# A change to a kernel

A Trainium2 kernel in raw Bass. Each change is traced through the code before it is run; then its result is given, and at the end why.

## The inputs

From the reference program:

~~~python
D_MODEL = 1024
BATCH = 1
SEQ = 512
DEPTH = 2
MEM_LEN = 256
EPS = 1e-6
ROPE_THETA = 500000.0
Q_BLOCK = 128
DIFF_HEADS = 8
DIFF_HEAD_DIM = 64
DIFF_V_DIM = 2 * DIFF_HEAD_DIM
DIFF_ROT_DIM = DIFF_HEAD_DIM // 4
DIFF_QK_WIDTH = DIFF_HEADS * 2 * DIFF_HEAD_DIM
DIFF_V_WIDTH = DIFF_HEADS * DIFF_V_DIM
DIFF_LAMBDA_STD = 0.1
MLA_HEADS = 8
MLA_Q_LORA = 512
MLA_KV_LORA = 256
MLA_NOPE_DIM = 64
MLA_ROPE_DIM = 32
MLA_V_DIM = 64
MLA_QK_DIM = MLA_NOPE_DIM + MLA_ROPE_DIM
MLA_V_WIDTH = MLA_HEADS * MLA_V_DIM
CROSS_HEADS = 4
CROSS_HEAD_DIM = 128
CROSS_WIDTH = CROSS_HEADS * CROSS_HEAD_DIM
N_BRANCHES = 3
FFN_HIDDEN = -(-8 * D_MODEL // (3 * 256)) * 256
IN_SIZES = (DIFF_QK_WIDTH, DIFF_QK_WIDTH, DIFF_V_WIDTH, MLA_Q_LORA, MLA_KV_LORA, MLA_ROPE_DIM, CROSS_WIDTH, N_BRANCHES * D_MODEL)
IN_COLS = sum(IN_SIZES)
IN_SPLIT_POINTS = tuple(sum(IN_SIZES[:j + 1]) for j in range(len(IN_SIZES) - 1))
kernel_name = "hybrid_diffattn_mla_memxattn_gated_trunk"
def setup_inputs(seed: int = 0) -> dict:
    key = jax.random.key(seed)
    ks = iter(jax.random.split(key, 32))
    def w(shape):
        return jax.random.normal(next(ks), shape, jnp.float32) * (shape[-2] ** -0.5)
    def gain(shape):
        return 1.0 + 0.02 * jax.random.normal(next(ks), shape, jnp.float32)
    x = jax.random.normal(next(ks), (BATCH, SEQ, D_MODEL), jnp.float32)
    mem = jax.random.normal(next(ks), (BATCH, MEM_LEN, D_MODEL), jnp.float32)
    offsets = jax.random.randint(next(ks), (BATCH, 1), 0, 1024, dtype=jnp.int32)
    positions = offsets + jnp.arange(SEQ, dtype=jnp.int32)[None, :]
    return {
        "x": x,
        "mem": mem,
        "positions": positions,
        "attn_norm_w": gain((DEPTH, D_MODEL)),
        "w_in": w((DEPTH, D_MODEL, IN_COLS)),
        "diff_lambda": DIFF_LAMBDA_STD * jax.random.normal(next(ks), (DEPTH, 4, DIFF_HEAD_DIM), jnp.float32),
        "diff_subln_w": gain((DEPTH, DIFF_V_DIM)),
        "w_o_diff": w((DEPTH, DIFF_V_WIDTH, D_MODEL)),
        "mla_q_norm_w": gain((DEPTH, MLA_Q_LORA)),
        "mla_w_uq": w((DEPTH, MLA_Q_LORA, MLA_HEADS * MLA_QK_DIM)),
        "mla_kv_norm_w": gain((DEPTH, MLA_KV_LORA)),
        "mla_w_ukv": w((DEPTH, MLA_KV_LORA, MLA_HEADS * (MLA_NOPE_DIM + MLA_V_DIM))),
        "w_o_mla": w((DEPTH, MLA_V_WIDTH, D_MODEL)),
        "mem_norm_w": gain((DEPTH, D_MODEL)),
        "w_mem_kv": w((DEPTH, D_MODEL, 2 * CROSS_WIDTH)),
        "w_o_cross": w((DEPTH, CROSS_WIDTH, D_MODEL)),
        "w_out": w((DEPTH, D_MODEL, D_MODEL)),
        "ffn_norm_w": gain((DEPTH, D_MODEL)),
        "w_gate_up": w((DEPTH, D_MODEL, 2 * FFN_HIDDEN)),
        "w_down": w((DEPTH, FFN_HIDDEN, D_MODEL)),
        "final_norm_w": gain((D_MODEL,)),
    }
def setup_inputs(seed=0):
    import zlib
    import numpy as np
    out = dict(_drawn_inputs(seed))
    spreads = {}
    factors = {'attn_norm_w': 2.793,
     'diff_subln_w': 4.478,
     'mla_q_norm_w': 8.0,
     'mla_kv_norm_w': 8.0,
     'mem_norm_w': 8.0,
     'ffn_norm_w': 2.901,
     'final_norm_w': 2.949}
    for name, (base, spread) in spreads.items():
        noise = np.random.default_rng([zlib.crc32(name.encode()), seed]).standard_normal(out[name].shape)
        drawn = base * np.exp(spread * noise) if base else spread * noise
        out[name] = __import__('jax').numpy.asarray(drawn.astype(out[name].dtype))
    for name, factor in factors.items():
        out[name] = (out[name] * factor).astype(out[name].dtype)
    return out
~~~

## The kernel

This version passes the check below. Parts that the changes do not touch are left out, as marked.

~~~python
import math
from contextlib import ExitStack
import numpy as np
import concourse.bass as bass
from concourse import mybir
F32 = mybir.dt.float32
F32R = mybir.dt.float32r
BF16 = mybir.dt.bfloat16
I32 = mybir.dt.int32
ACT = mybir.ActivationFunctionType
ALU = mybir.AluOpType
AX = mybir.AxisListType
P = 128
D = 1024
SEQ = 512
MEM = 256
# ... lines 17 to 19 left out
KD = D // P
NT = SEQ // P
# ... lines 22 to 30 left out
HALF = SEQ // 2
# ... lines 32 to 34 left out
CROSS_SCALE = 128 ** -0.5
C_CKV, C_XQ = 3584, 3872
T_DQ, T_DK, T_DV, T_CQ, T_XQ, T_GATE = 0, 8, 16, 24, 28, 32
MASKED = -3.0e38
LN_EXP = "natural_log_exp_and_others"
# ... lines 40 to 46 stand in the diff
CAUSAL = NT * (NT + 1) // 2 * P
G_ATTN, G_FFN, G_MEM, G_Q, G_KV, G_SUB, G_LAM, G_N = 0, 8, 16, 24, 28, 30, 31, 32
GAIN_COLS = DEPTH * G_N + KD
def q_off(t):
    return P * t * (t + 1) // 2
def k_off(j):
    return P * (NT * j - j * (j - 1) // 2)
class Tally:
    def __init__(self, sem, by, before=1, **stages):
        self.sem, self.by, self.start, total = sem, by, {}, 0
# ... lines 57 to 59 left out
        self.total, self.before = total, before
    def at(self, layer, stage, step=0, k=0):
        base, per = self.start[stage]
        return layer * self.total + step * per + (self.before + base + k)
# ... lines 64 to 68 left out
def build_trunk(nc, x, mem, x_rows, positions, w_in, w_ckv, diff_lambda, w_o_diff, mla_w_uq, mla_w_ukv, w_o_mla, w_mem_kv,
                w_o_cross, w_out, w_gate_up, w_down, gain_cols, out, table_scratch, x_scratch, gate_scratch, rstd_scratch, v_scratch, c_scratch):
    ctx = ExitStack()
    with ctx:
        def sem(name):
            return ctx.enter_context(nc.semaphore(name))
# ... lines 75 to 83 left out
        xT = here("xT", [P, KD, SEQ])
# ... lines 85 to 91 left out
        h_hi = here("h_hi", [P, KD, SEQ], F32R)
        h_lo = here("h_lo", [P, KD, SEQ], F32R)
        raw = [here(f"raw{s}", [P, KD * P]) for s in range(2)]
        w_hi = [here(f"w_hi{s}", [P, KD * P], F32R) for s in range(4)]
        w_lo = [here(f"w_lo{s}", [P, KD * P], F32R) for s in range(4)]
# ... lines 97 to 113 left out
        gains = here("gains", [P, P])
# ... lines 115 to 124 left out
        def at(name, offset, shape, dt=F32):
            return nc.alloc_sbuf_tensor_at(name, shape, dt, offset=base + offset)
# ... lines 127 to 130 left out
        mem_hi = at("mem_hi", 0, [P, KD, MEM], F32R)
# ... lines 132 to 136 left out
        memT = at("memT", 88 * KB, [P, KD, MEM])
# ... lines 138 to 141 left out
        T = 56 * KB
# ... lines 143 to 180 left out
        gate_n_raw = at("gate_n_raw", T + 5 * KB, [P, 2, SEQ])
# ... lines 182 to 185 left out
        x_ss, x_root, x_work = (at(n, 43 * KB + 64 * i, [P, NT]) for i, n in enumerate(("x_ss", "x_root", "x_work")))
# ... lines 187 to 194 left out
        x_row = at("x_row", 64 * KB, [P, NT, D])
        mem_square = at("mem_square", 24 * KB, [P, KD, MEM])
        y_out = nc.alloc_sbuf_tensor_at("y_out", [P, NT, D], F32, offset=h_at)
        proj = [bank("proj0"), bank("proj1")]
        score = [bank("score0"), bank("score1"), bank("score2")]
# ... lines 200 to 204 left out
        raw_full = [sem("raw_full0"), sem("raw_full1")]
        SLOTS = dict(N=(6, 1), C=(4, CROSS - 1), A=(5, 1), Z=(9, 1), B=(5, HEADS - 1), L=(5, 1), E=(8, 2), F=(4, 2), G=(4, FT // 2), H=(8, 4))
        slot_hi = Tally(sem("slot_hi"), "act", **SLOTS)
        assert sum(per * steps for per, steps in SLOTS.values()) % 4 == 0
        slot_lo = Tally(sem("slot_lo"), "pool", 2, **SLOTS)
        slot_done = Tally(sem("slot_done"), "pe", **SLOTS)
# ... lines 211 to 243 left out
        GATE = dict(N=(2, 1), A=(2, 1), Z=(1, 1), B=(2, HEADS - 1), L=(5, 1))
        gate_copied = Tally(sem("gate_copied"), "act", **GATE)
# ... lines 246 to 272 left out
        kv_ready = Tally(sem("kv_ready"), "ve", Z=(NT, 1))
# ... lines 274 to 284 left out
        gl_ready = Tally(sem("gl_ready"), "ve", N1=(1, 1))
        mem_loaded = Tally(sem("mem_loaded"), "act", H=(32, 1))
        memh_hi = Tally(sem("memh_hi"), "act", N1=(KD, 1))
        memh_lo = Tally(sem("memh_lo"), "ve", N1=(KD, 1))
# ... lines 289 to 293 left out
        oc_used = Tally(sem("oc_used"), "ve", E=(4, 2))
# ... lines 295 to 300 left out
        gate_used = Tally(sem("gate_used"), "ve", **HID)
        hid_ready = Tally(sem("hid_ready"), "ve", **HID)
        hid_split_hi = Tally(sem("hid_split_hi"), "act", **HID)
        hid_split = Tally(sem("hid_split"), "ve", **HID)
# ... lines 305 to 311 stand in the diff
        x_squared, x_rooted, x_root_ready, mem_squared, mem_added, mem_summed, mem_rooted, mem_sum_full, mem_rstd_done = (
            sem(n) for n in ("x_squared", "x_rooted", "x_root_ready", "mem_squared", "mem_added", "mem_summed", "mem_rooted", "mem_sum_full", "mem_rstd_done"))
        n_sum_high, n_sum_split = sem("n_sum_high"), sem("n_sum_split")
        half_done, half_added, half_squared, half_summed = (sem(n) for n in ("half_done", "half_added", "half_squared", "half_summed"))
        y_ready, y_flipped, y_copied, y_rstd, stored = (sem(n) for n in ("y_ready", "y_flipped", "y_copied", "y_rstd", "stored"))
        y_scaled = [sem("y_scaled0"), sem("y_scaled1")]
        vec_step = Tally(sem("vec_step"), "ve", N1=(4, 1), C=(2, CROSS), A=(1, 1), P=(14, 1), B=(13, HEADS - 1), L=(7, 1),
                         E=(4, 2), N2=(4, 1), G=(2, FT // 2))
        tallies = [
            sq_done, sq_added, sum_high, sum_split, slot_hi, slot_done, tile_done, uq_copied, k_nope_copied, mv_high, mv_split, mq_copied, low_copied, om_done, score_full, bias_ready,
            exp_done, prob_ready, flip_full, flip_hi, flip_read, att_full, att_read, kv_copied,
            mla_ready, diff_ready, qk_hi, qk_split, x_stored, x_loaded, mem_loaded, xq_copied, v_copied, v_flipped, v_stored, v_loaded, v_high, v_split, c_flipped, c_stored, c_loaded, c_high, c_split, gate_copied, *gate_stored, gate_n_stored,
# ... lines 324 to 329 left out
        def ring(stage, s, e=0):
            first, per = slot_done.start[stage]
            return (first + e * per + s) % 4
        def of_head(n, k):
            return ("Z", 0, (8, 0, 7)[k]) if n == 0 else ("B", n - 1, (0, 1, 3)[k])
        V, Q, K = range(3)
        def flip_of(h, k):
            return flip[k % 2]
        def half_of(h):
            return slice(64 * (h % 2), 64 * (h % 2) + 64)
        def rope_of(h):
            return slice(ROPE_M * (h % 4), ROPE_M * (h % 4) + ROPE_M)
        def start_counts(engine, by, started=()):
            for t in tallies:
                if t.by == by and t not in started:
                    engine.sem_inc(t.sem, 1)
# ... lines 346 to 357 stand in the diff
                half = ring(stage, s, step if stage == "B" else 0) % 2
                for col, src in parts:
                    sp.dma_start(raw[half][:, col:col + src.shape[1]], src).then_inc(raw_full[half], 16)
            def tiles(w, l, k0, k1, tile, width=P):
                v = w[l:l + 1, bass.ds(tile, 1), :, k0 * width:k1 * width]
                return v.rearrange("a t p c -> (a t p) c")
            def whole(w, l, tile):
                return (0, tiles(w, l, 0, 4, tile)), (4 * P, tiles(w, l, 4, 8, tile))
            def cross_slots(l, i):
                slot(l, "C", i, 0, *whole(w_in, l, i + (T_XQ + 1)))
                slot(l, "C", i, 1, *whole(w_mem_kv, l, i + 1))
                slot(l, "C", i, 2, *whole(w_mem_kv, l, i + (CROSS + 1)))
# ... lines 370 to 372 left out
            def wide(l, half):
                return (0, tiles(mla_w_ukv, l, 0, 1, half, 512)), (512, tiles(mla_w_ukv, l, 1, 2, half, 512))
            def gate(l, i):
                return whole(w_in, l, T_GATE + i)
            def store_values(l, h):
                sp.wait_ge(v_flipped.sem, v_flipped.at(l, "B", h, 1))
                sp.wait_ge(v_loaded.sem, v_loaded.at(l, "B", h))
                sp.dma_start(v_scratch[h % 2, :, :], v_turned[:, :]).then_inc(v_stored.sem, 16)
            def load_values(l, h):
                sp.wait_ge(v_stored.sem, v_stored.at(l, "B", h, 16))
                sp.wait_ge(v_split.sem, v_split.at(l, "B", h - 1))
                blocks = v_scratch[h % 2, :, :].rearrange("(a j) (t b i) -> b j t a i", a=4, t=NT, b=4)
                for b in range(4):
# ... lines 386 to 396 stand in the diff
                    load_x_row(0)
                    load_x_row(1)
# ... lines 399 to 406 stand in the diff
                for i in range(2):
                    slot(l, "A", 0, i, *gate(l, GATES_A + i))
                for s, (k, n) in enumerate(KV_ROWS):
                    slot(l, "A", 0, 2 + s, (0, tiles(w_ckv, l, k, k + n - 1, 0, KV_LORA + ROPE_M)),
                         ((n - 1) * (KV_LORA + ROPE_M), tiles(w_ckv, l, k + n - 1, k + n, 0, KV_LORA + ROPE_M)))
                slot(l, "Z", 0, 0, *whole(w_in, l, T_DQ))
                slot(l, "Z", 0, 1, *two_tiles(l, 4))
                slot(l, "Z", 0, 2, *two_tiles(l, 0))
                slot(l, "Z", 0, 3, *two_tiles(l, 2))
                slot(l, "Z", 0, 4, *gate(l, GATES_Z))
                slot(l, "Z", 0, 5, *wide(l, 0))
                slot(l, "Z", 0, 6, *wide(l, 1))
# ... lines 419 to 443 left out
                        slot(l, "E", jj, 2 * e, (0, tiles(w_o_mla, l, 0, 4, j)), (4 * P, tiles(w_o_cross, l, 0, 4, j)))
# ... lines 445 to 459 left out
            for n, t in enumerate((0, 2)):
                sp.wait_ge(y_scaled[0], n + 1)
                sp.dma_start(out[0, t * P:(t + 1) * P, :], y_out[:, t, :]).then_inc(stored, 16)
            sp.wait_ge(stored, 16 * NT)
        @block.gpsimd
        def _(pool):
# ... lines 466 to 471 left out
            for b in range(2):
                g.memset(pool_mark[:, b:b + 1], 0.0).then_inc(slot_lo.sem, 1)
# ... lines 474 to 487 left out
            g.memset(eps[:, :], EPS)
            step(g.memset(mask[:, :, :], 0.0))
            for half in range(2):
                step(g.affine_select(out=mask[:, half, :], in_=mask[:, half, :], compare_op=ALU.is_ge, fill=MASKED,
# ... lines 492 to 506 stand in the diff
                    pool.wait_ge(slot_hi.sem, r * 4 + (slot_hi.before + s + 5))
                    low(s)
        @block.tensor
        def _(pe):
            mm = nc.tensor.matmul
            start_counts(pe, "pe")
            def product(pieces):
                last = len(pieces) - 1
                for n, (o, sh, sl, mh, ml) in enumerate(pieces):
                    mm(o, sh, mh, start=n == 0, stop=False)
                    mm(o, sh, ml, start=False, stop=False)
                    ins = mm(o, sl, mh, start=False, stop=n == last)
                return ins
            def unit(l, stage, step, s, b, free, n, rhs, width=P, cols=SEQ, first=0, before=None, start=True, stop=True, w=None):
                pe.wait_ge(slot_lo.sem, slot_lo.at(l, stage, step, s + 1))
# ... lines 522 to 536 left out
            def unit_high_first(l, stage, step, s, b, free, rhs, cols=SEQ, before=None, between=None):
                pe.wait_ge(slot_hi.sem, slot_hi.at(l, stage, step, s + 1))
                pe.wait_ge(free[0].sem, free[1])
                w = ring(stage, s)
                o = (proj[b] if isinstance(b, int) else b)[:, 0:cols]
                for k in range(KD):
                    if before:
                        before(k)
                    rh, rl = rhs(k)
                    mm(o, w_hi[w][:, k * P:(k + 1) * P], rh, start=k == 0, stop=False)
                    mm(o, w_hi[w][:, k * P:(k + 1) * P], rl, start=False, stop=False)
                if between:
                    between()
                pe.wait_ge(slot_lo.sem, slot_lo.at(l, stage, step, s + 1))
                for k in range(KD):
                    ins = mm(o, w_lo[w][:, k * P:(k + 1) * P], rhs(k)[0], start=False, stop=k == KD - 1)
                return ins
            def h_rhs(k):
# ... lines 555 to 563 left out
            def causal_scores(l, h, n):
                pe.wait_ge(exp_done.sem, exp_done.at(l, "B", h, 4 * n))
                for b, group in enumerate(((3,), (2, 0), (1,))):
                    for t in group:
                        o = score[b][:, 384 * (t == 0):384 * (t == 0) + (t + 1) * P]
                        cols = slice(t * P, (t + 1) * P)
# ... lines 570 to 595 left out
            def latent_attend(l, h):
                pe.wait_ge(flip_read.sem, flip_read.at(l, "B", h, 3))
                pe.wait_ge(att_read.sem, att_read.at(l, "B", h))
                for j in range(NT):
                    cols = slice(k_off(j), k_off(j) + SEQ - j * P)
# ... lines 601 to 617 left out
            def latent_keys(l, banks):
# ... lines 619 to 621 left out
                for s, (k0, n) in enumerate(KV_ROWS):
                    w = ring("A", 2 + s)
                    pe.wait_ge(slot_lo.sem, slot_lo.at(l, "A", 0, 3 + s))
                    for t, b in enumerate(banks):
                        c = slice(t * P, (t + 1) * P)
                        for k in range(n):
                            o, m, first = b[:, 0:width], slice(k * width, (k + 1) * width), k0 + k == 0
# ... lines 629 to 656 left out
            def head(l, h):
# ... lines 658 to 660 left out
                unit(l, "B", h, 0, 0, (gate_copied, gate_copied.at(l, "B", h)) if h else (diff_ready, diff_ready.at(l, "B", 0, 2)),
                     KD, h_rhs, w=w(0)).then_inc(slot_done.sem, 1)
# ... lines 663 to 668 left out
                unit(l, "B", h, 1, 1, (ssq_read, ssq_read.at(l, "B", h)) if h else (v_copied, v_copied.at(l, "B", 0, 1)),
                     KD, h_rhs, w=w(1)).then_inc(slot_done.sem, 1)
# ... lines 671 to 681 left out
            def last_head(l, h):
                def gate(i, b, free):
                    unit(l, "L", 0, i, b, free, KD, h_rhs).then_inc(slot_done.sem, 1)
# ... lines 685 to 703 left out
                pe.wait_ge(slot_lo.sem, slot_lo.at(l, "E", jj, 2 * e + 1))
                pe.wait_ge(om_used.sem, om_used.at(l, "E", jj, e))
                pe.wait_ge(oc_used.sem, oc_used.at(l, "E", jj, e))
# ... lines 707 to 745 left out
            def project_xq(l, i):
                unit(l, "C", i, 0, 0, (kv_copied, kv_copied.at(l, "C", i + 1)), KD, h_rhs).then_inc(slot_done.sem, 1)
            def mem_rhs(k):
                return mem_hi[:, k, :], mem_lo[:, k, :]
            def project_mem(l, stage, step, s, b, free):
                unit(l, stage, step, s, b, free, KD, mem_rhs, cols=MEM).then_inc(slot_done.sem, 1)
            def project_cq(l, i):
                unit(l, "C", i, 3, 1, (kv_copied, kv_copied.at(l, "C", i + 1, 1)), KD, h_rhs).then_inc(slot_done.sem, 1)
# ... lines 754 to 762 left out
            def spread_x():
                pe.wait_ge(x_root_ready, 1)
                pe.wait_ge(ssq_read.sem, ssq_read.at(0, "N1"))
                for t in range(NT):
                    ins = mm(ssq[:, t * P:(t + 1) * P], x_root[:, t:t + 1].to_broadcast([P, P]), ident[:, :], start=True, stop=True)
                ins.then_inc(ssq_full.sem, 1)
            def spread_memory():
                pe.wait_ge(mem_rooted, 1)
                for t in range(NM):
                    ins = mm(att[:, t * P:(t + 1) * P], mem_root[:, t:t + 1].to_broadcast([P, P]), ident[:, :], start=True, stop=True)
# ... lines 773 to 804 stand in the diff
                    pe.wait_ge(pair_lo.sem, pair_lo.at(l, "A", 0, k + 1 - KD))
                unit(l, "N", 0, 0, 0, (kv_copied, kv_copied.at(l, "C")), KD, h_rhs, before=tile_split).then_inc(slot_done.sem, 1)
                unit(l, "N", 0, 1, score[1], (oc_used, oc_used.at(l, "E")), KD, h_rhs).then_inc(slot_done.sem, 1)
                pe.wait_ge(n_sum_split, 1)
                pe.wait_ge(ssq_read.sem, ssq_read.at(l, "N1"))
                mm(ssq[:, :], ones_r[:, :], q_sum_hi[:, :], start=True, stop=False)
                mm(ssq[:, :], ones_r[:, :], q_sum_lo[:, :], start=False, stop=True).then_inc(ssq_full.sem, 1)
                unit(l, "N", 0, 2, 1, (tile_ready, tile_ready.at(l, "C")), KD, h_rhs).then_inc(slot_done.sem, 1)
            def new_layer(l):
# ... lines 814 to 817 left out
                unit_high_first(l, "N", 0, 3, flip[0], (flip_read, flip_read.at(l, "N")), h_rhs).then_inc(slot_done.sem, 1)
                unit_high_first(l, "N", 0, 4, score[1], (gate_copied, gate_copied.at(l, "N", 0, 1)), mem_rhs, cols=MEM,
                                between=None if l else spread_x, before=lambda k: pe.wait_ge(memh_lo.sem, memh_lo.at(l, "N1", 0, k + 1))).then_inc(slot_done.sem, 1)
# ... lines 821 to 824 left out
            for l in range(DEPTH):
                new_layer(l)
                for i in range(CROSS - 1):
                    cross_scores(l, i)
                    if i == 0:
                        pe.wait_ge(gate_copied.sem, gate_copied.at(l, "N", 0, 2))
# ... lines 831 to 839 left out
                unit(l, "A", 0, 0, 0, (kv_copied, kv_copied.at(l, "C", CROSS)), KD, h_rhs).then_inc(slot_done.sem, 1)
# ... lines 841 to 864 left out
                for jj in range(2):
                    for e in range(4):
# ... lines 867 to 871 left out
                                pe.wait_ge(outs_split.sem, outs_split.at(l, "E", 0, SPLIT.index(k) + 1))
                        if e:
                            both(l, jj, e)
                        else:
                            unit(l, "E", jj, 2 * e, score[0], (om_used, om_used.at(l, "E", jj, e)), 4,
                                 lambda k: (outs_hi[:, 8 + k, :], outs_lo[:, 8 + k, :]), before=lambda k: split(8 + k)).then_inc(om_done.sem, 1)
                            unit(l, "E", jj, 2 * e, score[1], (oc_used, oc_used.at(l, "E", jj, e)), 4,
                                 lambda k: (outs_hi[:, 12 + k, :], outs_lo[:, 12 + k, :]), first=4 * P,
                                 before=lambda k: split(12 + k)).then_inc(slot_done.sem, 1)
# ... lines 881 to 889 left out
                                pe.wait_ge(mix_split.sem, mix_split.at(l, "E", 0, k + 1))
                        unit(l, "F", jj, e, e % 2, (tile_ready, tile_ready.at(l, "F", jj, e - 1)), KD,
                             lambda k: (mix_hi[:, k, :], mix_lo[:, k, :]), before=mixed).then_inc(slot_done.sem, 1)
                unit(l, "G", 0, 0, 0, (tile_ready, tile_ready.at(l, "F", 1, 3)), KD, h_rhs,
                     before=lambda k: pe.wait_ge(pair_lo.sem, pair_lo.at(l, "F", 0, k + 1))).then_inc(slot_done.sem, 1)
# ... lines 895 to 928 left out
            def last_down(half, c, n, k):
                w, o, cols = ring("H", 4 + c), proj[1 - half][:, 0:HALF], slice(half * HALF, (half + 1) * HALF)
# ... lines 931 to 957 left out
            for half in range(2):
                for c, n in enumerate(DOWN):
# ... lines 960 to 964 left out
                        sum_half(0)
            flip_half(1)
            sum_half(1)
        @block.scalar
# ... lines 969 to 974 stand in the diff
            def copy(out, in_):
                return sc.activation(out, in_, ACT.Copy)
            def split_ahead(l, stage, step, s, e=0):
                n = slot_hi.index(l, stage, step, s)
                act.wait_ge(slot_done.sem, slot_done.at(l, stage, step, s))
                q = s + AHEAD
                w = ring(stage, q, e)
                act.wait_ge(raw_full[w % 2], n * 16 + (AHEAD * 16 + (16 if w % 2 else 32)))
                copy(w_hi[w][:, :], raw[w % 2][:, :]).then_inc(slot_hi.sem, 1)
            def copy_gate(l, stage, step, s, b, k):
# ... lines 985 to 987 left out
                copy(gate_out[k % 2][:, :], proj[b][:, :]).then_inc(gate_copied.sem, 1)
            def store_gate(l, stage, step, k, i, first=0):
                act.wait_ge(gate_copied.sem, gate_copied.at(l, stage, step, k - first + 1))
                act.dma_start(gate_scratch[bass.ds(i, 1), :, :].rearrange("a p n -> (a p) n"), gate_out[k % 2][:, :]).then_inc(gate_stored[k % 2].sem, 16)
            def load_gates(l, jj, e):
                for g in range(3):
                    act.dma_start(gate_in[:, 3 * (e % 2) + g, :],
                                  gate_scratch[bass.ds(jj * 4 + (e + g * KD), 1), :, :].rearrange("a p n -> (a p) n")).then_inc(gate_loaded[e % 2].sem, 16)
# ... lines 996 to 1006 left out
            def flip_high(l, stage, step, k, dst, src):
                act.wait_ge(flip_full.sem, flip_full.at(l, stage, step, k + 1))
                copy(dst, src).then_inc(flip_hi.sem, 1)
# ... lines 1010 to 1146 left out
                act.wait_ge(gate_n_stored.sem, gate_n_stored.at(l, "N", 0, 32))
# ... lines 1148 to 1192 left out
            def memory_high(l, i):
                act.wait_ge(att_full.sem, att_full.at(l, "C", i))
                act.wait_ge(c_loaded.sem, c_loaded.at(l, "C", i))
                copy(v_hi[:, 0:NM, :], c_rows[:, :, :]).then_inc(c_high.sem, 1)
            def first_slot(s):
# ... lines 1198 to 1219 stand in the diff
                act.wait_ge(slot_done.sem, slot_done.at(l, "N", 0, 2 + 2 * i))
                copy(gate_n_raw[:, i, :], (score[1], flip[0])[i][:, :]).then_inc(gate_copied.sem, 1)
                store_early_gate(l, i)
            def store_early_gate(l, i):
                act.wait_ge(gate_copied.sem, gate_copied.at(l, "N", 0, i + 1))
                act.dma_start(gate_scratch[GATES_N + i, :, :], gate_n_raw[:, i, :]).then_inc(gate_n_stored.sem, 16)
# ... lines 1226 to 1230 left out
            def row_squares(rows, landed, sums, squared, t0, t1):
                for t in range(t0, t1):
                    act.wait_ge(landed[t], 16)
                    sc.activation(rows[:, t, :], rows[:, t, :], ACT.Square, scale=float(D) ** -0.5, accum_out=sums[:, t:t + 1]).then_inc(squared, 1)
            def memory_squares(k0, k1):
                for k in range(k0, k1):
                    sc.activation(mem_square[:, k, :], memT[:, k, :], ACT.Square, scale=float(D) ** -0.5).then_inc(mem_squared, 1)
# ... lines 1238 to 1255 stand in the diff
                    store_early_gate(l, 1)
                else:
                    act.wait_ge(tile_ready.sem, tile_ready.at(l, "C"))
                    act.dma_start(x_scratch[:, 6:8, :], xT[:, 6:8, :]).then_inc(x_stored.sem, 16)
                    act.wait_ge(sq_added.sem, sq_added.at(l, "C"))
                    copy(q_sum_hi[:, :], x_sum[:, :]).then_inc(n_sum_high, 1)
                    act.wait_ge(mem_loaded.sem, mem_loaded.at(l, "H"))
                    memory_tiles(l)
                    keep_gate(l, 0)
                    split_ahead(l, "N", 0, 1)
                    rms(l, "N1", 0, 0, r=rstd_x)
# ... lines 1267 to 1270 left out
                act.wait_ge(rstd_done.sem, rstd_done.at(l, "N1", 0, 1))
                if l == 0:
                    act.sem_inc(ssq_read.sem, 1)
                    act.sem_inc(rms_ready.sem, 1)
# ... lines 1275 to 1289 left out
            def later_cross(l, i, tile, first=False):
                if l:
                    tiles = bass.ds(2 * i, 2)
# ... lines 1293 to 1321 left out
                    act.wait_ge(x_stored.sem, x_stored.at(0, "N1", 0, 64))
# ... lines 1323 to 1325 left out
                act.wait_ge(rstd_stored.sem, rstd_stored.at(l, "N", 0, 16))
# ... lines 1327 to 1387 left out
                            act.wait_ge(gate_scaled.sem, gate_scaled.at(l, "E", jj, 3 * e + g + 1))
# ... lines 1389 to 1393 left out
                        act.wait_ge(mix_ready.sem, mix_ready.at(l, "E", jj, e + 1))
# ... lines 1395 to 1453 left out
            for half in range(2):
                cols, pair_t, t = slice(half * HALF, (half + 1) * HALF), slice(2 * half, 2 * half + 2), 2 * half + 1
# ... lines 1456 to 1467 left out
        def _(ve):
# ... lines 1469 to 1573 left out
            def out_qk(l, h, which, b, last=None):
                stage, step, s = of_head(h, which)
                ve.wait_ge(slot_done.sem, slot_done.at(l, stage, step, s + 1))
                last = last or (qk_split, qk_split.at(l, "B", h, 1 if which == K else 0))
# ... lines 1578 to 1586 left out
            def norm(l, stage, k0, src, gain, n, hi, lo):
                def low(k):
                    ve.wait_ge(pair_hi.sem, pair_hi.at(l, stage, 0, k0 + k + 1))
                    v.tensor_tensor(lo[:, k, :], pair[:, (k0 + k) % 2, :], hi[:, k, :].bitcast(F32), ALU.subtract).then_inc(pair_lo.sem, 1)
# ... lines 1591 to 1606 left out
                ve.wait_ge(outs_split_hi.sem, outs_split_hi.at(l, "E", 0, SPLIT.index(k) + 1))
# ... lines 1608 to 1684 left out
                ve.wait_ge(gate_loaded[b].sem, gate_loaded[b].at(l, "E", jj, 48 * (e // 2 + 1)))
# ... lines 1686 to 1708 left out
            def memory_low(l, i):
                ve.wait_ge(c_high.sem, c_high.at(l, "C", i))
                v.tensor_tensor(v_lo[:, 0:NM, :], c_rows[:, :, :], v_hi[:, 0:NM, :].bitcast(F32), ALU.subtract).then_inc(c_split.sem, 1)
# ... lines 1712 to 1714 left out
            def out_xq(l, stage, step):
                ve.wait_ge(slot_done.sem, slot_done.at(l, stage, step, 1))
                v.tensor_tensor(qT[:, :], proj[0][:, :], rstd_x[:, :], ALU.mult).then_inc(xq_copied.sem, 1)
            def out_v(l, h, b):
                stage, step, s = of_head(h, V)
                ve.wait_ge(slot_done.sem, slot_done.at(l, stage, step, s + 1))
                v.tensor_tensor(vT[:, :], proj[b][:, :], rstd_x[:, :], ALU.mult).then_inc(v_copied.sem, 1)
# ... lines 1722 to 1724 left out
            def out_cq(l, i, stage, step, s):
                ve.wait_ge(slot_done.sem, slot_done.at(l, stage, step, s + 1))
                v.tensor_tensor(one(cq_raw, i), proj[1][:, :], rstd_x[:, :], ALU.mult).then_inc(tile_ready.sem, 1)
            def out_residual(l, stage, step, k, s, b, tile, gain):
                ve.wait_ge(slot_done.sem, slot_done.at(l, stage, step, s))
                v.tensor_tensor(one(xT, tile), one(xT, tile), proj[b][:, :], ALU.add).then_inc(tile_ready.sem, 1)
                ve.wait_ge(tile_ready.sem, tile_ready.at(l, stage, step, k + 1))
                ve.wait_ge(pair_lo.sem, pair_lo.at(l, stage, step, k - 1))
                v.tensor_scalar(pair[:, k % 2, :], one(xT, tile), gains[:, bass.ds(tile + gain, 1)], None, ALU.mult).then_inc(pair_ready.sem, 1)
                ve.wait_ge(pair_hi.sem, pair_hi.at(l, stage, step, k + 1))
                v.tensor_tensor(one(h_lo, tile), pair[:, k % 2, :], one(h_hi, tile).bitcast(F32), ALU.subtract).then_inc(pair_lo.sem, 1)
# ... lines 1736 to 1738 left out
                pre[0] += 1
                ins.then_inc(pre_chain, 1)
                ve.wait_ge(pre_chain, pre[0])
            ve.wait_ge(in_gain, 16)
            for k in range(KD):
# ... lines 1744 to 1753 stand in the diff
                v.tensor_copy(pos_f[:, :], pos_i[:, :])
                for kind in range(2):
                    ins = v.tensor_tensor(freq_own[:, kind, :], freq_row[:, kind, :], ident[:, :], ALU.mult)
                now(ins)
                now(v.tensor_reduce(freq[:, :], freq_own[:, :, :], AX.X, ALU.add))
# ... lines 1759 to 1801 left out
            def new_layer(l):
                begin(l, "N1")
                def layer_gains():
                    v.tensor_copy(gl[:, :], gains[:, l * G_N:(l + 1) * G_N]).then_inc(gl_ready.sem, 1)
                    ve.wait_ge(gl_ready.sem, gl_ready.at(l, "N1", 0, 1))
                if l:
                    ve.wait_ge(n_sum_high, 1)
# ... lines 1809 to 1818 stand in the diff
                if l == 0:
                    add_memory(0, 2)
                    ve.wait_ge(x_rooted, 1)
                    newton(x_root, n=NT, work=x_work, sums=x_ss).then_inc(x_root_ready, 1)
                    add_memory(2, KD - 1)
                chain(v.memset(q_sum[:, :], 0.0))
                if l == 0:
                    ve.wait_ge(ssq_full.sem, ssq_full.at(l, "N1", 0, 1))
                    v.tensor_copy(rstd_x[:, :], ssq[:, :]).then_inc(rstd_done.sem, 1)
                else:
                    rms(l, "N1", 0)
                    newton(rstd_x).then_inc(rstd_done.sem, 1)
                ve.wait_ge(rstd_done.sem, rstd_done.at(l, "N1", 0, 1))
                out_xq(l, "N", 0)
                if l == 0:
                    ve.wait_ge(slot_done.sem, slot_done.at(l, "N", 0, 4))
                    v.tensor_copy(gate_n_raw[:, 1, :], flip[0][:, :]).then_inc(gate_copied.sem, 1)
# ... lines 1836 to 1924 left out
                        ve.wait_ge(sig_ready.sem, sig_ready.at(l, "E", jj, 3 * e + 1))
                        ve.wait_ge(om_done.sem, om_done.at(l, "E", jj, e + 1))
                        ve.wait_ge(mix_split.sem, mix_split.at(l, "E", jj, e))
                        v.tensor_tensor(mix[:, :], score[0][:, :], gates[1], ALU.mult).then_inc(om_used.sem, 1)
                        ve.wait_ge(sig_ready.sem, sig_ready.at(l, "E", jj, 3 * e + 2))
                        ve.wait_ge(slot_done.sem, slot_done.at(l, "E", jj, 2 * e + 1))
                        v.tensor_tensor(gates[2], score[1][:, :], gates[2], ALU.mult).then_inc(oc_used.sem, 1)
                        ve.wait_ge(oc_used.sem, oc_used.at(l, "E", jj, e + 1))
                        chain(v.tensor_tensor(mix[:, :], mix[:, :], gates[2], ALU.add))
                        ve.wait_ge(sig_ready.sem, sig_ready.at(l, "E", jj, 3 * e + 3))
                        ve.wait_ge(slot_done.sem, slot_done.at(l, "E", jj, 2 * e + 2))
                        v.tensor_tensor(gates[0], score[2][:, :], gates[0], ALU.mult).then_inc(od_used.sem, 1)
                        ve.wait_ge(od_used.sem, od_used.at(l, "E", jj, e + 1))
                        v.tensor_tensor(mix[:, :], mix[:, :], gates[0], ALU.add).then_inc(mix_ready.sem, 1)
                        ve.wait_ge(mix_split_hi.sem, mix_split_hi.at(l, "E", jj, e + 1))
# ... lines 1940 to 1942 left out
                ve.wait_ge(x_loaded.sem, x_loaded.at(l, "E", 0, 16))
# ... lines 1944 to 1990 left out
            for half in range(2):
                cols, t = slice(half * HALF, (half + 1) * HALF), 2 * half
# ... lines 1993 to 2014 left out
        for first, name in ((G_ATTN, "attn_norm_w"), (G_FFN, "ffn_norm_w"), (G_MEM, "mem_norm_w"), (G_Q, "mla_q_norm_w"),
                            (G_KV, "mla_kv_norm_w"), (G_SUB, "diff_subln_w")):
# ... lines 2017 to 2019 left out
    for first, rows in layout.items():
# ... lines 2021 to 2060 left out
~~~

## The check

Each version is built for the chip and then run in the instruction-level simulator with its race detector on. The run must end, and the outputs must be finite and agree with the reference within bounds. A version can fail by a data race, a semaphore race, a deadlock, NaN or inf, wrong values, a read of memory that it has not written, or a refusal by the build. The simulator fills memory that was never written with NaN and refuses most reads of bytes that still belong to an earlier tile. The race detector takes semaphore waits and drains, with what follows from them, as order. Queue order serves between TensorE's matmuls and transposes, except in the row-tile case below; on another engine it does not order a compute instruction's write after an earlier compute instruction's read, whatever the distance. It also counts as data races, when nothing orders them, two engines on one PSUM bank and 32-partition quadrant, reads included; two matmuls from different row tiles of one tiling mode into one bank and quadrant; and two Pool instructions in which different Q7 cores both read or both write the same 16 partitions, the cores being counted from each operand's start partition. A wait on an engine's compute instruction covers its earlier compute instructions. Most reads of SBUF or PSUM bytes last written under another tensor's name are refused, padding included.

## Change 1, to the kernel above

~~~diff
--- before.py
+++ after.py
@@ -40,7 +40,7 @@
 SQRT = "sqrt_and_others"
 SPLIT = (0, 1, 2, 3, 4, 5, 8, 9, 10, 6, 12, 13, 11, 14, 15, 7)
 AHEAD = 3
-WARM = 13
+WARM = 9
 GATES = 3 * KD
 GATES_N, GATES_A, GATES_Z, GATES_B, GATES_L = 0, 2, 4, 5, 19
 NOPE, ROPE_M, V_M = 64, 32, 64
@@ -305,7 +305,9 @@
         const_step, const_ready = sem("const_step"), sem("const_ready")
         in_gain, in_mem, in_pos, in_lam = (sem(n) for n in ("in_gain", "in_mem", "in_pos", "in_lam"))
         in_x_row = [sem(f"in_x_row{t}") for t in range(NT)]
-        in_x = [sem(f"in_x{quarter}") for quarter in range(4)]
+        in_x = [sem(f"in_x{k}") for k in range(KD)]
+        in_first = [sem(f"in_first{s}") for s in range(2)]
+        first_high, first_low = sem("first_high"), sem("first_low")
         pre_act = sem("pre_act")
         pre_chain = sem("pre_chain")
         pre_vec, tables_stored, rope_ready = (sem(n) for n in ("pre_vec", "tables_stored", "rope_ready"))
@@ -346,12 +348,10 @@
         block = ctx.enter_context(nc.Block())
         @block.sync
         def _(sp):
-            def load_x(quarter):
-                k = slice(quarter * 2, (quarter + 1) * 2)
-                sp.dma_start(xT[:, k, :], x[:, k, :]).then_inc(in_x[quarter], 16)
+            def load_x(k):
+                sp.dma_start(xT[:, k, :], x[:, k, :]).then_inc(in_x[k], 16)
             def load_x_row(t):
                 sp.dma_start(x_row[:, t, :], x_rows[:, t, :]).then_inc(in_x_row[t], 16)
-            load_x(0)
             def slot(l, stage, step, s, *parts):
                 sp.wait_ge(slot_lo.sem, slot_lo.at(l, stage, step, s - 1))
                 assert len(parts) == 2
@@ -386,11 +386,18 @@
                     rows = v_rows[h % 2][32 * b:32 * b + 32, :, :].rearrange("j t (a i) -> j t a i", a=4)
                     sp.dma_start(rows, blocks[b]).then_inc(v_loaded.sem, 16)
             for l in range(DEPTH):
-                slot(l, "N", 0, 0, *whole(w_in, l, T_XQ))
                 if l == 0:
-                    for quarter in range(1, 4):
-                        load_x(quarter)
-                slot(l, "N", 0, 1, *gate(l, GATES_N))
+                    sp.dma_start(raw[0][:, 0:4 * P], tiles(w_in, l, 0, 4, T_XQ)).then_inc(in_first[0], 16)
+                    for k in range(4):
+                        load_x(k)
+                    for half, tile in enumerate((T_XQ, T_GATE + GATES_N)):
+                        sp.sem_inc(raw_full[half], 16)
+                        sp.dma_start(raw[half][:, 4 * P:], tiles(w_in, l, 4, 8, tile)).then_inc(raw_full[half], 16)
+                    for k in range(4, KD):
+                        load_x(k)
+                else:
+                    slot(l, "N", 0, 0, *whole(w_in, l, T_XQ))
+                    slot(l, "N", 0, 1, *gate(l, GATES_N))
                 slot(l, "N", 0, 2, *whole(w_in, l, T_CQ))
                 if l == 0:
                     sp.dma_start(memT[:, :, :], mem[:, :, :]).then_inc(in_mem, 16)
@@ -399,8 +406,9 @@
                 slot(l, "N", 0, 3, *gate(l, GATES_N + 1))
                 if l == 0:
                     load_x_row(2)
+                slot(l, "N", 0, 4, *whole(w_mem_kv, l, 0))
+                if l == 0:
                     load_x_row(3)
-                slot(l, "N", 0, 4, *whole(w_mem_kv, l, 0))
                 slot(l, "N", 0, 5, *whole(w_mem_kv, l, CROSS))
                 with sp.Fori(0, CROSS - 1) as i:
                     cross_slots(l, i)
@@ -492,15 +500,20 @@
                                      base=0, pattern=[[-1, P]], channel_multiplier=1))
             g.memset(pool_mark[:, 2:3], 0.0).then_inc(const_ready, 1)
             total = slot_lo.total * DEPTH
-            def low(s):
-                for c in range(0, KD * P, 2 * P):
+            def low(s, first=0):
+                for c in range(first, KD * P, 2 * P):
                     cols = slice(c, c + 2 * P)
                     ins = g.tensor_tensor(w_lo[s][:, cols], raw[s % 2][:, cols], w_hi[s][:, cols].bitcast(F32), ALU.subtract)
                 ins.then_inc(slot_lo.sem, 1)
-            for s in range(1, 4):
+            pool.wait_ge(first_high, 2)
+            for c in range(0, 4 * P, 2 * P):
+                cols = slice(c, c + 2 * P)
+                g.tensor_tensor(w_lo[1][:, cols], raw[1][:, cols], w_hi[1][:, cols].bitcast(F32), ALU.subtract)
+            pool.wait_ge(slot_hi.sem, slot_hi.before + 2)
+            pool.wait_ge(slot_lo.sem, slot_lo.at(0, "N", 0, 1))
+            low(1, 4 * P)
+            for s in range(2, 4):
                 pool.wait_ge(slot_hi.sem, slot_hi.before + s + 1)
-                if s == 1:
-                    pool.wait_ge(slot_lo.sem, slot_lo.at(0, "N", 0, 1))
                 low(s)
             with pool.Fori(0, total // 4 - 1) as r:
                 for s in range(4):
@@ -773,32 +786,41 @@
                 ins.then_inc(mem_sum_full, 1)
             def first_layer():
                 l = 0
-                w, o = ring("N", 0), proj[0][:, :]
-                pe.wait_ge(slot_hi.sem, slot_hi.at(l, "N", 0, 1))
+                units = ((0, proj[0][:, :]), (1, score[1][:, :]))
+                pe.wait_ge(first_high, 1)
                 pe.wait_ge(kv_copied.sem, kv_copied.at(l, "C"))
+                pe.wait_ge(oc_used.sem, oc_used.at(l, "E"))
                 def high(k):
                     pe.wait_ge(pair_hi.sem, pair_hi.at(l, "A", 0, k + 1 - KD))
-                    mm(o, w_hi[w][:, k * P:(k + 1) * P], h_hi[:, k, :], start=k == 0, stop=False)
+                    for u, o in units:
+                        if k == 0 and u:
+                            pe.wait_ge(first_high, 2)
+                        if k == 4:
+                            pe.wait_ge(slot_hi.sem, slot_hi.at(l, "N", 0, u + 1))
+                        mm(o, w_hi[u][:, k * P:(k + 1) * P], h_hi[:, k, :], start=k == 0, stop=False)
                 def low_rows(k):
                     pe.wait_ge(pair_lo.sem, pair_lo.at(l, "A", 0, k + 1 - KD))
-                    return mm(o, w_hi[w][:, k * P:(k + 1) * P], h_lo[:, k, :], start=False, stop=k == KD - 1)
-                def low_weights(k):
-                    mm(o, w_lo[w][:, k * P:(k + 1) * P], h_hi[:, k, :], start=False, stop=False)
-                high(0)
-                low_rows(0)
-                high(1)
-                low_rows(1)
-                pe.wait_ge(slot_lo.sem, slot_lo.at(l, "N", 0, 1))
-                low_weights(0)
-                low_weights(1)
-                high(2)
-                low_weights(2)
-                for k in range(3, KD):
+                    for u, o in units:
+                        mm(o, w_hi[u][:, k * P:(k + 1) * P], h_lo[:, k, :], start=False, stop=False)
+                def low_weights(u, first, last):
+                    o = units[u][1]
+                    for k in range(first, last):
+                        ins = mm(o, w_lo[u][:, k * P:(k + 1) * P], h_hi[:, k, :], start=False, stop=k == KD - 1)
+                    return ins
+                for k in range(4):
+                    high(k)
+                    if k:
+                        low_rows(k - 1)
+                pe.wait_ge(first_low, 1)
+                low_weights(0, 0, 4)
+                for k in range(4, KD):
                     high(k)
                     low_rows(k - 1)
-                    low_weights(k)
-                low_rows(KD - 1).then_inc(slot_done.sem, 1)
-                unit_high_first(l, "N", 0, 1, score[1], (oc_used, oc_used.at(l, "E")), h_rhs).then_inc(slot_done.sem, 1)
+                low_rows(KD - 1)
+                pe.wait_ge(slot_lo.sem, slot_lo.at(l, "N", 0, 1))
+                low_weights(0, 4, KD).then_inc(slot_done.sem, 1)
+                pe.wait_ge(slot_lo.sem, slot_lo.at(l, "N", 0, 2))
+                low_weights(1, 0, KD).then_inc(slot_done.sem, 1)
                 unit_high_first(l, "N", 0, 2, 1, (tile_ready, tile_ready.at(l, "C")), h_rhs).then_inc(slot_done.sem, 1)
             def later_layer(l):
                 def tile_split(k):
@@ -969,6 +991,7 @@
         def _(act):
             sc = nc.scalar
             act.dma_start(gains[:, 0:GAIN_COLS], gain_cols[:, :]).then_inc(in_gain, 16)
+            act.dma_start(raw[1][:, 0:4 * P], w_in[0:1, bass.ds(T_GATE + GATES_N, 1), :, 0:4 * P].rearrange("a t p c -> (a t p) c")).then_inc(in_first[1], 16)
             opening = (pair_hi, slot_hi)
             for t in opening:
                 act.sem_inc(t.sem, 1)
@@ -1198,22 +1221,29 @@
                 act.wait_ge(raw_full[s % 2], 32 * (s // 2 + 1))
                 copy(w_hi[s][:, :], raw[s % 2][:, :]).then_inc(slot_hi.sem, 1)
             def first_tile(k):
-                act.wait_ge(in_x[k // 2], 16)
+                act.wait_ge(in_x[k], 16)
                 sc.activation(h_hi[:, k, :], xT[:, k, :], ACT.Copy, scale=gains[:, k:k + 1]).then_inc(pair_hi.sem, 1)
             def memory_tiles(l):
-                if l == 0:
-                    act.wait_ge(in_mem, 16)
                 for k in range(KD):
                     c = l * G_N + G_MEM + k
                     sc.activation(mem_hi[:, k, :], memT[:, k, :], ACT.Copy, scale=gains[:, c:c + 1]).then_inc(memh_hi.sem, 1)
             sc.preload_act_table_set(LN_EXP)
+            def first_half(s):
+                act.wait_ge(in_first[s], 16)
+                copy(w_hi[s][:, 0:4 * P], raw[s][:, 0:4 * P]).then_inc(first_high, 1)
+            def second_half(s):
+                act.wait_ge(raw_full[s], 32)
+                copy(w_hi[s][:, 4 * P:], raw[s][:, 4 * P:]).then_inc(slot_hi.sem, 1)
+            first_half(0)
             act.wait_ge(in_gain, 16)
             first_tile(0)
-            first_tile(1)
-            first_slot(0)
-            for k in range(2, KD):
+            first_half(1)
+            for k in range(1, 4):
                 first_tile(k)
-            first_slot(1)
+            for s in range(2):
+                second_half(s)
+            for k in range(4, KD):
+                first_tile(k)
             start_counts(act, "act", opening)
             act.wait_ge(const_ready, 4)
             def keep_gate(l, i):
@@ -1238,18 +1268,18 @@
             def new_layer(l):
                 if l == 0:
                     first_slot(2)
-                    memory_tiles(l)
+                    act.wait_ge(in_mem, 16)
+                    memory_squares(0, KD)
                     row_squares(x_row, in_x_row, x_ss, x_squared, 0, 2)
                     first_slot(3)
                     store_early_gate(l, 0)
                     act.dma_start(lam_in[:, :, :, :].rearrange("p l a d -> p (l a d)"),
                                   diff_lambda.rearrange("l a d -> (l a d)").partition_broadcast(P)).then_inc(in_lam, 16)
                     act.dma_start(pos_i[:, :], positions.partition_broadcast(P)).then_inc(in_pos, 16)
-                    memory_squares(0, 4)
-                    row_squares(x_row, in_x_row, x_ss, x_squared, 2, NT)
+                    row_squares(x_row, in_x_row, x_ss, x_squared, 2, 3)
+                    split_ahead(l, "N", 0, 1)
+                    row_squares(x_row, in_x_row, x_ss, x_squared, 3, NT)
                     root(x_ss, x_root, x_squared, NT, x_rooted)
-                    split_ahead(l, "N", 0, 1)
-                    memory_squares(4, KD)
                     split_ahead(l, "N", 0, 2)
                     root(att[:, 0:NM], mem_root, mem_summed, 1, mem_rooted)
                     split_ahead(l, "N", 0, 3)
@@ -1744,10 +1774,13 @@
                 ve.wait_ge(pair_hi.sem, k + 2)
                 v.scalar_tensor_tensor(h_lo[:, k, :], xT[:, k, :], gains[:, k:k + 1], h_hi[:, k, :].bitcast(F32),
                                        ALU.mult, ALU.subtract).then_inc(pair_lo.sem, 1)
-                if k == 1:
+                if k == 0:
+                    ve.wait_ge(first_high, 1)
+                    v.tensor_tensor(w_lo[0][:, 0:4 * P], raw[0][:, 0:4 * P], w_hi[0][:, 0:4 * P].bitcast(F32), ALU.subtract).then_inc(first_low, 1)
+                if k == 3:
                     ve.wait_ge(slot_hi.sem, slot_hi.at(0, "N", 0, 1))
                     ve.wait_ge(slot_lo.sem, slot_lo.at(0, "N"))
-                    v.tensor_tensor(w_lo[0][:, :], raw[0][:, :], w_hi[0][:, :].bitcast(F32), ALU.subtract).then_inc(slot_lo.sem, 1)
+                    v.tensor_tensor(w_lo[0][:, 4 * P:], raw[0][:, 4 * P:], w_hi[0][:, 4 * P:].bitcast(F32), ALU.subtract).then_inc(slot_lo.sem, 1)
             def rope_angles():
                 ve.wait_ge(const_ready, 4)
                 ve.wait_ge(in_pos, 16)
@@ -1809,10 +1842,20 @@
                     v.tensor_tensor(q_sum_lo[:, :], x_sum[:, :], q_sum_hi[:, :].bitcast(F32), ALU.subtract).then_inc(n_sum_split, 1)
                     layer_gains()
                 else:
-                    ve.wait_ge(slot_done.sem, slot_done.at(l, "N", 0, 2))
-                    v.tensor_copy(gate_n_raw[:, 0, :], score[1][:, :]).then_inc(gate_copied.sem, 1)
+                    ve.wait_ge(in_mem, 16)
+                def memory_tile(k):
+                    c = l * G_N + G_MEM + k
+                    v.tensor_scalar(mem_hi[:, k, :], memT[:, k, :], gains[:, c:c + 1], None, ALU.mult).then_inc(memh_hi.sem, 1)
+                if l == 0:
+                    ve.wait_ge(memh_hi.sem, memh_hi.at(l, "N1"))
+                    memory_tile(0)
                 for k in range(KD):
                     c = l * G_N + G_MEM + k
+                    if l == 0 and k < KD - 1:
+                        memory_tile(k + 1)
+                    if l == 0 and k == 3:
+                        ve.wait_ge(slot_done.sem, slot_done.at(l, "N", 0, 2))
+                        v.tensor_copy(gate_n_raw[:, 0, :], score[1][:, :]).then_inc(gate_copied.sem, 1)
                     ve.wait_ge(memh_hi.sem, memh_hi.at(l, "N1", 0, k + 1))
                     v.scalar_tensor_tensor(mem_lo[:, k, :], memT[:, k, :], gains[:, c:c + 1],
                                            mem_hi[:, k, :].bitcast(F32), ALU.mult, ALU.subtract).then_inc(memh_lo.sem, 1)
~~~

### Trace

1. Hunks in order.
- `WARM` goes from 13 to 9.
- `in_x` becomes one semaphore per k (8); `in_first[0..1]`, `first_high` and `first_low` are new.
- SP: per-k x loads; slots N0 and N1 of layer 0 load as halves into `raw[0]` and `raw[1]`, with a `sem_inc` of 16 on `raw_full`; `load_x_row(3)` moves behind slot N4.
- Pool: the low part of slot 1 is done in two halves.
- PE: `first_layer` interleaves two units, in `proj[0]` and `score[1]`.
- ACT: a DMA of the first half of `raw[1]`, half copies, no layer-0 `memory_tiles`, and squares and splits reordered.
- VE: `w_lo[0]` in halves; layer 0 now writes `mem_hi`; the gate copy moves to k == 3.

2. `WARM` is used only on unprinted lines. Its loop cannot be traced. What follows it on PE is queue-ordered TensorE work.

3. Do the counts on `raw_full` still add up? For half 0, `sp.sem_inc(raw_full[half], 16)` plus one DMA of 16 gives 32. `second_half` waits for 32, so both must arrive. The first half of the bytes has its own `in_first`, waited for at 16 in `first_half`. Slot 2 adds two DMAs of 16 and `first_slot(2)` waits for 64; slot 3 likewise on `raw_full[1]`. `split_ahead(l, "N", 0, 1)` has n = 1, q = 4, w = 0 and waits for 16 + 48 + 32 = 96, which is slots 0, 2 and 4. With s = 2 it waits for 32 + 48 + 16 = 96, which is slots 1, 3 and 5. The counts agree.

4. Can a refill overtake a reader of `raw`? Slot 2 waits for `slot_lo.at(0,"N",0,1)` = 3. The starts give 2, and the third increment is VE's subtract of `raw[0][:, 4 * P:]`. VE read the first half earlier, and it waited for `slot_hi` 2, which covers both ACT copies. Slot 3 waits for 4, incremented by the last instruction of `low(1, 4 * P)`; Pool's first-half subtracts are earlier on Pool, and Pool waited for `first_high` 2 and `slot_hi` 3. Slot 1's first half comes by ACT's queue, into bytes disjoint from SP's, and ACT waits for `in_first[1]`. The refills are ordered.

5. Can the `slot_lo` increments of VE and Pool cross? VE waits for `slot_lo.at(0, "N")` = 2 before it makes 3, and Pool waits for 3 before `low(1, 4 * P)` makes 4. They follow one another. `low(2)` waits for `slot_hi` 4 and `low(3)` for 5; in the loop, r = 0, s = 0 waits for 1 + 0 + 5 = 6, slot 4's copy.

6. PE, first trip: `high(0)` waits for `pair_hi`, does u = 0 after `first_high` 1, then waits for 2 and does u = 1 in `score[1]`, both with start. k = 1..3 follow with `low_rows(0..2)`. `first_low` 1 opens `low_weights(0, 0, 4)`. At k = 4 the waits are `slot_hi` 2 for u = 0 and 3 for u = 1. `low_rows(3..6)` run in the loop and `low_rows(7)` after it. `low_weights(0, 4, KD)` waits for `slot_lo` 3 and stops at k = 7; `low_weights(1, 0, KD)` waits for 4. Each unit gets all 24 products.

Could two open groups clear each other's bits? The Trainium skill's PSUM page says the first matmul's clear reaches one 2 KiB bank and the quadrants it writes. `proj[0]` and `score[1]` are separate banks, so no partial sum is lost.

7. Is a `w_hi` slot reused too early? `split_ahead` for slot 4 writes `w_hi[0]` after `slot_done` 1, which sits on the last matmul of unit 0. PE had by then waited for `first_low` and `slot_lo` 3, so VE's reads of `w_hi[0]` are covered. Slot 5 writes `w_hi[1]` after the next `slot_done`, behind `slot_lo` 4 and Pool's reads. Pool's new `w_lo[0]` needs `slot_hi` 6, itself after `slot_done`. The reuse is safe.

8. VE, opening loop: k = 0 waits for `pair_hi` 2 and `first_high` 1; k = 3 waits for `slot_hi` 2. ACT gives these in the order half 0, tile 0, half 1, tiles 1 to 3, both second halves, tiles 4 to 7, with DMA waits only. `xT` tile k is read by VE after ACT's `in_x[k]` wait, through `pair_hi`. There is no cycle here. Any further wait on `in_x` would be on an unprinted line.

9. `mem_hi` now comes from VE in layer 0. The tally `memh_hi` belongs to "act", so ACT's start count adds 1. Could that increment meet VE's own waits? `ve.wait_ge(memh_hi.sem, memh_hi.at(l, "N1"))` waits for 1 before `memory_tile(0)`, so the start is ordered first. At k = 0 tile 1 is issued, then `at(.., 1)` = 2 is awaited: start plus tile 0. At k = 3 tile 4 is issued and 5 awaited; at k = 7 no tile is added and 9 is awaited, start plus eight. VE's same-engine read of `mem_hi` therefore has a semaphore. ACT's layer-1 increments follow `mem_loaded` and `n_sum_high` work that depends on VE's layer-0 results.

`memT` is covered by the new `ve.wait_ge(in_mem, 16)`. The operand form, `tensor_scalar` with a [P, 1] gain, is the one used for `pair`; inputs and output are SBUF. PE waits for `memh_lo` k + 1, a later VE instruction than `mem_hi` tile k, so the stationary read is covered.

10. Does the gate copy inside the VE loop close a cycle? It waits for `slot_done` of unit 1, which needs Pool's `slot_lo` 4, ACT's `second_half(1)` and VE's opening loop, all earlier. ACT's `store_early_gate(l, 0)` waits for that copy; before it ACT needs `first_slot(3)`, whose slot waits for `slot_lo` 4 only. PE reuses `score[1]` in unit 4 behind `gate_copied.at(l, "N", 0, 1)`. `gate_n_raw[:, 0]` spans 61 to 63 KB, below `x_row` at 64 KB. No cycle and no overlap.

11. ACT reorder: `act.wait_ge(in_mem, 16)` precedes `memory_squares(0, KD)`, and `mem_square` at 24 to 32 KB is apart from `memT` (88 to 96), `mem_hi` (0 to 8) and `x_row` (64 to 80). Counts of `mem_squared` and `x_squared` are the same totals. `row_squares(3, NT)` needs `in_x_row[3]`, issued after slot 4, which waits for `slot_lo` 5 from `low(2)`; `low(2)` needs `first_slot(2)`, ACT's first act in the layer. `split_ahead` before it needs slot 4 and `slot_done` 1. The order closes. The places at 8 to 24 KB lie on unprinted lines.

12. Semaphores grow by 8; the total is not printed. Every new name is made before use, and `bass.ds(T_GATE + GATES_N, 1)` selects tile 32, the tile that `gate(l, GATES_N)` loads.

13. Nothing traced fails. The riskiest new access is VE writing and re-reading `mem_hi` under ACT's tally, closed by the wait for `memh_hi.at(l, "N1")` and the per-k wait. Next comes `w_lo[1]` in two Pool passes, closed by `slot_lo` 4. The remaining doubt is in unprinted lines: the warm-up, other users of `in_x`, and neighbours of the moved writes. The forecast is that it passes.

Verdict before the run: it passes the check (chance of passing: 84 in 100).

### Result

The version passed the check. It also gave the right result on a Trainium2 chip.

## Why change 1 passed

A near version failed with a semaphore race:

~~~text
SemaphoreRace: DVE (I-12994) waits for semaphore $176 memh_hi >= 2, which can be met by Activation (I-9846) (incremented it to 1), DVE (I-12991) (incremented it to 2) and also by DVE (I-12991) (incremented it to 2), DVE (I-12992) (incremented it to 3): on hardware the wait may pass after either.
~~~

From that version to this one:

~~~diff
--- before.py
+++ after.py
@@ -1848,4 +1848,5 @@
                     v.tensor_scalar(mem_hi[:, k, :], memT[:, k, :], gains[:, c:c + 1], None, ALU.mult).then_inc(memh_hi.sem, 1)
                 if l == 0:
+                    ve.wait_ge(memh_hi.sem, memh_hi.at(l, "N1"))
                     memory_tile(0)
                 for k in range(KD):
~~~

The most fragile place is `memh_hi`. The tally belongs to "act", so `start_counts(act, "act", opening)` adds its first 1, yet in layer 0 `memory_tile` now makes VE add the eight others. Two engines increment one semaphore, and ACT does so only after its eight `first_tile` calls.

The line that orders them is `ve.wait_ge(memh_hi.sem, memh_hi.at(l, "N1"))`, a wait for 1 before `memory_tile(0)`. Only ACT's start can meet it, so after it tile 0 gives 2, tile 1 gives 3, and tile 7 gives 9. The wait at k = 0, for 2, then means start plus tile 0.

The near version differs by that one line, and its message names the result. VE's I-12994 waits for `memh_hi >= 2`. It could be met by Activation I-9846 (to 1) and DVE I-12991 (to 2), or by I-12991 (to 2) and I-12992 (to 3). These are likely the start count and the first two memory tiles.

The deciding rule, that one wait must not be reachable through different increments, comes from the message and the check. The semaphore counts come from the code.

The trace in hindsight. Step 9 decided it: it asked whether the start could meet VE's own waits and closed it with the very line the near version lacks; its 1, 2, 5 and 9 recount correctly. Steps 7 and 11 have one slip: "after `slot_done` 1" and "`slot_done` 1". `slot_done.at(l, "N", 0, 1)` includes the start count, so the value awaited is 2; the ordering argument stands. Step 9 misnames PE's read of `mem_hi`: `mem_rhs` is passed as `rhs`, so it is the moving operand, not the stationary one. Its "`memh_lo` k + 1" is likewise the argument of `at`, and the value awaited is k + 2 with the start count; the read is covered all the same. Step 2 rested on left-out lines for `WARM`, steps 8 and 13 for other users of `in_x`, step 11 for the places at 8 to 24 KB, and step 9 partly for ACT's layer-1 increments. The pass settles these doubts for the simulator, and the separate chip run gave the right result.

To carry over. When work moves to another engine but its semaphore's start count stays with the old one, check that the start is ordered before each of the new engine's increments that a wait counting the start leaves out; a wait for the start before the new engine's first increment is enough.
